# A change to a kernel

A Trainium2 kernel in Tile. Each change is traced through the code before it is run; then its result is given, and at the end why.

## The inputs

From the reference program:

~~~python
D_MODEL = 1024
BATCH = 1
SEQ = 1024
DEPTH = 1
DEC_BATCH = 1
DEC_SEQ = 32
PAST_LEN = 256
CHUNK = 64
GLA_HEADS = 4
GLA_DK = 64
GLA_DV = 128
GLA_LR = 16
GLA_GATE_TAU = 16.0
GDN_HEADS = 4
GDN_DK = 128
GDN_DV = 128
CONV_W = 4
GLA_QK = GLA_HEADS * GLA_DK
GLA_V = GLA_HEADS * GLA_DV
GDN_QK = GDN_HEADS * GDN_DK
GDN_V = GDN_HEADS * GDN_DV
GDN_QKV = 2 * GDN_QK + GDN_V
D_MIX = GLA_V + GDN_V
IN_SIZES = (GLA_QK, GLA_QK, GLA_V, GLA_LR, GLA_V, GDN_QKV, GDN_HEADS, GDN_HEADS, GDN_V)
N_IN = GLA_QK * 2 + GLA_V * 2 + GLA_LR + GDN_QKV + 2 * GDN_HEADS + GDN_V
PEER_HEADS = 8
PEER_QDIM = 256
PEER_HALF = PEER_QDIM // 2
N_KEYS = 128
N_EXPERTS = N_KEYS * N_KEYS
PEER_TOPK = 16
PEER_BLOCK = 256
NORM_EPS = 1e-6
kernel_name = "hymba_gla_gdn_peer_stream_step"
_drawn_inputs = setup_inputs
def setup_inputs(seed: int = 0) -> dict:
    key = jax.random.key(seed)
    ks = jax.random.split(key, 24)
    f32 = jnp.float32
    nrm = lambda k, shape, scale: jax.random.normal(k, shape, f32) * scale
    dt = jnp.exp(jax.random.uniform(ks[12], (DEPTH, GDN_HEADS), f32, math.log(1e-3), math.log(1e-1)))
    return {
        "x_prompt": nrm(ks[0], (BATCH, SEQ, D_MODEL), 1.0),
        "x_sample": nrm(ks[1], (DEC_BATCH, DEC_SEQ, D_MODEL), 1.0),
        "state_gla": nrm(ks[2], (DEPTH, DEC_BATCH, GLA_HEADS, GLA_DK, GLA_DV), 0.1),
        "state_gdn": nrm(ks[3], (DEPTH, DEC_BATCH, GDN_HEADS, GDN_DK, GDN_DV), 0.1),
        "state_gdn_conv": nrm(ks[4], (DEPTH, DEC_BATCH, CONV_W - 1, GDN_QKV), 1.0),
        "norm_mix_w": 1.0 + nrm(ks[5], (DEPTH, D_MODEL), 0.02),
        "w_in": nrm(ks[6], (DEPTH, D_MODEL, N_IN), D_MODEL ** -0.5),
        "gla_w_gk2": nrm(ks[7], (DEPTH, GLA_LR, GLA_QK), GLA_LR ** -0.5),
        "gla_b_gk": nrm(ks[8], (DEPTH, GLA_QK), 0.1),
        "gla_norm_w": 1.0 + nrm(ks[9], (DEPTH, GLA_DV), 0.02),
        "gdn_conv_w": nrm(ks[10], (DEPTH, CONV_W, GDN_QKV), CONV_W ** -0.5),
        "gdn_a_log": jnp.log(jax.random.uniform(ks[11], (DEPTH, GDN_HEADS), f32, 1.0, 16.0)),
        "gdn_dt_bias": jnp.log(jnp.expm1(dt)),
        "gdn_norm_w": 1.0 + nrm(ks[13], (DEPTH, GDN_DV), 0.02),
        "w_out": nrm(ks[14], (DEPTH, D_MIX, D_MODEL), D_MIX ** -0.5),
        "norm_ffn_w": 1.0 + nrm(ks[15], (DEPTH, D_MODEL), 0.02),
        "peer_wq": nrm(ks[16], (DEPTH, D_MODEL, PEER_HEADS * PEER_QDIM), D_MODEL ** -0.5),
        "peer_k1": nrm(ks[17], (DEPTH, PEER_HEADS, N_KEYS, PEER_HALF), PEER_HALF ** -0.5),
        "peer_k2": nrm(ks[18], (DEPTH, PEER_HEADS, N_KEYS, PEER_HALF), PEER_HALF ** -0.5),
        "peer_u": nrm(ks[19], (DEPTH, N_EXPERTS, D_MODEL), D_MODEL ** -0.5),
        "peer_v": nrm(ks[20], (DEPTH, N_EXPERTS, D_MODEL), D_MODEL ** -0.5),
        "norm_final_w": 1.0 + nrm(ks[21], (D_MODEL,), 0.02),
    }
def setup_inputs(seed=0):
    import zlib
    import numpy as np
    out = dict(_drawn_inputs(seed))
    spreads = {}
    factors = {'gla_norm_w': 6.87,
     'gdn_norm_w': 7.304,
     'norm_ffn_w': 8.0,
     'peer_wq': 4.343,
     'peer_k1': 4.385,
     'peer_k2': 4.439,
     'peer_u': 4.698,
     'peer_v': 4.214,
     'norm_final_w': 2.745}
    for name, (base, spread) in spreads.items():
        noise = np.random.default_rng([zlib.crc32(name.encode()), seed]).standard_normal(out[name].shape)
        drawn = base * np.exp(spread * noise) if base else spread * noise
        out[name] = __import__('jax').numpy.asarray(drawn.astype(out[name].dtype))
    for name, factor in factors.items():
        out[name] = (out[name] * factor).astype(out[name].dtype)
    return out
~~~

## The kernel

This version passes the check below. Parts that the changes do not touch are left out, as marked.

~~~python
from contextlib import ExitStack, nullcontext
from itertools import chain
import numpy as np
import concourse.bass as bass
import concourse.tile as tile
from concourse import mybir
from concourse._compat import with_exitstack
from concourse.masks import make_identity
F32 = mybir.dt.float32
F32R = mybir.dt.float32r
I32 = mybir.dt.int32
U8 = mybir.dt.uint8
U16 = mybir.dt.uint16
BF16 = mybir.dt.bfloat16
AF = mybir.ActivationFunctionType
ALU = mybir.AluOpType
AX = mybir.AxisListType
P = 128
D = 1024
KB = D // P
SEQ = 1024
DEC = 32
NT = SEQ // P
EPS = 1e-6
NEG = -3.0e38
TOPK = 16
NCAND = 50
LENS = [16, 8, 5, 4, 3, 2, 2, 2]
OFFS = [0, 16, 24, 29, 33, 36, 38, 40, 42, 43, 44, 45, 46, 47, 48, 49]
PROJ = [[0, 1, "S"], [2, 3, 4], [5, 6, 7]]
GROUPS = [[0], [1, "S"], [2, 3], [4, 5], [6, 7]]
DENSE = [2, 3, 4, 5]
CB = 4
OB = 2
SB = {"s_w2k_128": 9, "s_w1k_256": 4, "s_w1k_64": 6, "s_qh": 2}
COMING = {1: [0, 1], 2: [2, 3]}
CP = 2
BGN = [0, 0, 14, 14, 14, 14, 14, 14, 14]
GORD = [2, 3, 4, 5]
GN = 2
WB = 2
UB = 3
VB = 5
NG = NT + 1 - len(DENSE)
WDB = 3
EARLY = [0, 1, "S"]
SP0 = 2
W2 = 10
TM = 4
GT = 32
def bc(ap, shape):
    return ap.to_broadcast(shape)
@with_exitstack
def layer_kernel(ctx: ExitStack, tc: tile.TileContext, A: dict):
    nc = tc.nc
    mm = nc.tensor.matmul
    const = ctx.enter_context(tc.tile_pool(name="const", bufs=1))
    dram = ctx.enter_context(tc.tile_pool(name="dram", bufs=1, space=bass.MemoryType.DRAM))
    psum = ctx.enter_context(tc.tile_pool(name="psum", bufs=1, space=bass.MemoryType.PSUM))
    gs = ctx.enter_context(tc.tile_pool(name="gs", bufs=1, side="right"))
    rctx = ExitStack()
    rt = rctx.enter_context(tc.tile_pool(name="rt", bufs=1))
    mctx = ExitStack()
    mc = mctx.enter_context(tc.tile_pool(name="mc", bufs=1))
    mx = mctx.enter_context(tc.tile_pool(name="mx", bufs=1))
    nbank = [0]
    def bank(name, stream=None):
        if stream is None:
            nbank[0] += 1
            stream = ("rt", "gla", "rt", "gla", "gdA", "gdB")[nbank[0] % 6]
        return psum.tile([P, 512], F32, name=name, tag=stream, bufs=1 if stream in ("gdA", "gdB") else 2)
    def mixer_tables():
        tc.keep_in_program_order(nc.scalar.preload_act_table_set("natural_log_exp_and_others"))
    mixer_tables()
    ident = const.tile([P, P], F32, name="ident")
    make_identity(nc, ident)
    ones = const.tile([P, P], F32, name="ones")
    nc.gpsimd.memset(ones, 1.0)
    eps = const.tile([P, 1], F32, name="eps")
    nc.vector.memset(eps, EPS)
    tri = mc.tile([P, P], F32, name="tri")
    nc.gpsimd.memset(tri, 1.0)
    nc.gpsimd.affine_select(out=tri, in_=tri, pattern=[[1, P]], base=0, channel_multiplier=-1,
                            compare_op=ALU.is_ge, fill=0.0)
    stc = mc.tile([P, P], F32, name="stc")
    nc.gpsimd.memset(stc, 1.0)
    nc.gpsimd.affine_select(out=stc, in_=stc, pattern=[[-1, P]], base=-1, channel_multiplier=1,
                            compare_op=ALU.is_ge, fill=0.0)
    iota128 = const.tile([P, P], F32, name="iota128")
    nc.gpsimd.iota(iota128, pattern=[[1, P]], base=0, channel_multiplier=0,
                   allow_small_or_imprecise_dtypes=True)
    offs = const.tile([P, 15], F32, name="offs")
    for q in range(15):
        nc.gpsimd.memset(offs[:, q:q + 1], float(OFFS[q + 1]))
    noffs = const.tile([P, 15], F32, name="noffs")
    nc.vector.tensor_scalar(noffs, offs, -1.0, 1.0, op0=ALU.mult, op1=ALU.add)
    def row_bcast(name, src, n, pool):
        t = pool.tile([P, n], F32, name=name)
        nc.sync.dma_start(t, bass.AP(tensor=src.tensor, offset=src.offset, ap=[[0, P], [1, n]]))
        return t
    def ntok(t):
        return DEC if t == "S" else P
    xres, h2d, xdram = {}, {}, {}
    MD = sum(ntok(t) for t in DENSE)
    dcol = {t: i * P for i, t in enumerate(DENSE)}
    h2Td = dram.tile([P, KB, MD], F32, name="h2Td")
    where, d_sm, d_qk, d_cv, d_tm = {}, [], [], [], []
    for g, ts in enumerate(PROJ):
# ... lines 109 to 111 left out
        d_sm.append(dram.tile([64, n], F32, name=f"d_sm{g}"))
        d_qk.append(dram.tile([P, 4, n], F32, name=f"d_qk{g}"))
        d_cv.append(dram.tile([P, 12, n], F32, name=f"d_cv{g}"))
        d_tm.append(dram.tile([3, n, 512], F32, name=f"d_tm{g}"))
    gd = dram.tile([P, P // CB, MD // GT, CB * GT], F32, name="gd")
    def rms_scale(x, n, pool):
        ss = pool.tile([P, 1], F32, name="rs_ss", bufs=3)
        if pool.name == "rt":
            junk = rt.tile([P, D], BF16, name="rs_junk", tag="T")
        elif pool.name == "dv":
            junk = dn.tile([P, D], BF16, name="rs_junk", tag="w", bufs=3)
        else:
            junk = gp.tile([P, D], F32, name="rs_junk", tag="vg", bufs=VB)
        nc.scalar.activation(junk[:n], x, AF.Square, accum_out=ss[:n])
        return inverse_rms(ss, n, pool)
    def inverse_rms(ss, n, pool):
        r = pool.tile([P, 1], F32, name="rs_r", bufs=3)
        nc.scalar.activation(r[:n], ss[:n], AF.Ln, bias=eps[:n], scale=1.0 / D)
        nc.scalar.activation(r[:n], r[:n], AF.Exp, scale=-0.5)
        return r
    def transpose_rows(dst, off, src, n, halves=(0, 1), stream=None):
        for half in halves:
            p = bank("ptr", stream)
            for j in range(4):
                b = (half * 4 + j if len(halves) == 2 else j) * P
                nc.tensor.transpose(p[:, j * P:j * P + n], src[:n, b:b + P],
                                    ident[:n, :n])
            nc.scalar.copy(dst[:, half * 4:half * 4 + 4, off:off + n],
                           p.rearrange("p (j t) -> p j t", j=4)[:, :, :n])
    def col(t):
        return SEQ if t == "S" else t * P
    def split(hi, lo, x):
        nc.scalar.copy(hi, x)
        nc.vector.tensor_tensor(lo, x, hi.bitcast(F32), op=ALU.subtract)
        return hi, lo
    def mm3(out, a, b, first, last, **kw):
        mm(out, a[0], b[0], start=first, stop=False, **kw)
        mm(out, a[1], b[0], start=False, stop=False, **kw)
        mm(out, a[0], b[1], start=False, stop=last, **kw)
    aA, egA, nrA = [], [], []
    for g, ts in enumerate(PROJ):
        aA.append(mc.tile([P, len(ts), 4], F32, name=f"aA{g}"))
        egA.append(mc.tile([P, len(ts), 12], F32, name=f"egA{g}"))
        nrA.append(mc.tile([P, len(ts), 20], F32, name=f"nrA{g}"))
    def pieces(g):
        ts = PROJ[g]
        nf = sum(t != "S" for t in ts)
        return [(0, nf, P)] + [(nf, nf + 1, DEC)] * (nf < len(ts))
    def frame_gates(g, p1, smT, dtb, nexa):
        ni = len(PROJ[g])
        a, eg = aA[g], egA[g]
        sm = p1.tile([P, ni, 8], F32, name="sm")
        if len(pieces(g)) > 1:
            nc.vector.memset(sm, 0.0)
        p = bank("psm", "rt")
        for i0, i1, n in pieces(g):
            for i in range(i0, i1):
                nc.tensor.transpose(p[:n, i * 64:(i + 1) * 64], smT[:64, i * P:i * P + n], ident[:64, :64])
            nc.scalar.copy(sm[:n, i0:i1, :],
                           p[:n, 64 * i0:64 * i1].rearrange("p (i c) -> p i c", c=64)[:, :, 36:44])
        S3 = [P, ni, 4]
        x = p1.tile(S3, F32, name="gx")
        nc.vector.tensor_tensor(x, sm[:, :, 0:4], bc(dtb[:, None, :], S3), op=ALU.add)
        e = p1.tile(S3, F32, name="ge")
        nc.vector.scalar_tensor_tensor(e, x, -1.0, x, op0=ALU.mult, op1=ALU.min)
        nc.scalar.activation(e, e, AF.Exp)
        ib = p1.tile(S3, F32, name="ib")
# ... lines 179 to 184 left out
        for j, m in enumerate((tri, stc, ones)):
            for i0, i1, n in pieces(g):
                o, w = (j * ni + i0) * 4, (i1 - i0) * 4
                r = P if j == 2 else n
                mm(pG[:r, o:o + w], m[:n, :r], a[:n, i0:i1, :], start=True, stop=True)
                nc.scalar.activation(eg[:r, i0:i1, 4 * j:4 * j + 4],
                                     pG[:r, o:o + w].rearrange("p (i h) -> p i h", h=4), AF.Exp)
        return ib
    def frame_norms(g, p1, ss, ib):
        ni = len(PROJ[g])
        nr = nrA[g]
        for i0, i1, n in pieces(g):
            nc.vector.tensor_scalar(ss[:n, i0:i1], ss[:n, i0:i1], EPS, None, op0=ALU.add)
        ln = p1.tile([P, ni, 8], F32, name="lnn")
        nc.scalar.activation(ln, ss, AF.Ln)
# ... lines 200 to 207 left out
    def project(g):
        tiles = PROJ[g]
        ni = len(tiles)
        N = (ni - 1) * P + ntok(tiles[-1])
        first, last = g == 0, g == len(PROJ) - 1
        sample = tiles[-1] == "S"
        streams = ("pv", "pv", "gla", "gla", "rt", "gdA", "gdB") if first else ("pv",)
        turn = [0]
        def pbank(name):
            turn[0] += 1
            return bank(name, streams[turn[0] % len(streams)])
        xin = []
        for t in tiles:
            x = rt.tile([P, D], F32, name="x", tag="xr", bufs=2)
            nc.sync.dma_start(x[:ntok(t)], A["xs"] if t == "S" else A["xp"][t * P:(t + 1) * P, :])
            xin.append(x)
            if t == tiles[0]:
                nmix = rt.tile([P, D], F32, name="nmix", tag="wqb", bufs=4)
                nc.sync.dma_start(nmix, bass.AP(tensor=A["nmix"].tensor, offset=A["nmix"].offset, ap=[[0, P], [1, D]]))
        hh = p1.tile([P, KB, 3 * P], F32R, name="hh")
        hl = p1.tile([P, KB, 3 * P], F32R, name="hl")
        def chunk(src):
            w = rt.tile(list(src.shape), F32, name="w", tag="wqb", bufs=4)
            nc.sync.dma_start(w, src)
            wh = p1.tile(list(src.shape), F32R, name="wh", tag="wh", bufs=WB)
            wl = p1.tile(list(src.shape), F32R, name="wl", tag="wl", bufs=WB)
            return split(wh, wl, w)
        for i, t in enumerate(tiles):
            n, x = ntok(t), xin[i]
            ss = p1.tile([P, 1], F32, name="ss", bufs=2)
            junk = rt.tile([P, D], BF16, name="rs_junk", tag="T")
# ... lines 239 to 251 left out
        def by_channel(src):
            p = pbank("pcm")
            for kh in range(2):
                w = chunk(src[kh])
                for a, b in ((w[0], hh), (w[0], hl), (w[1], hh)):
                    for k in range(4):
                        mm(p[:, :N], a[:, k], b[:, kh * 4 + k, :N], start=b is hh and a is w[0] and kh + k == 0,
                           stop=a is w[1] and kh * 4 + k == KB - 1)
            return p
        def row_tile():
            return p1.tile([P, 3 * P], F32, name="row", bufs=2)
        if first:
            cw = pk["cw"] = p1.tile([P, 12, 4], F32, name="cw")
            nc.sync.dma_start(cw, A["convw"])
            pk["gw"] = p1.tile([P, 2, P], F32, name="gw")
# ... lines 267 to 269 left out
            pk["hist"] = p1.tile([P, 12, 3], F32, name="hist")
            nc.vector.memset(pk["hist"], 0.0)
            pk["tails"] = p1.tile([P, 12, 3], F32, name="tails")
# ... lines 273 to 284 left out
        ss = p1.tile([P, ni, 8], F32, name="ssn")
# ... lines 286 to 288 left out
        def norms():
            b, sq = sqs.pop(0)
            pn = bank("pn", "rt")
            for i, t in enumerate(tiles):
                n, o = ntok(t), i * P + (3 if t == "S" else 0)
                mm(pn[:n, i:i + 1], sq[:, o:o + n], ones[:, 0:1], start=True, stop=True)
            for i0, i1, n in pieces(g):
                nc.scalar.copy(ss[:n, i0:i1, b], pn[:n, i0:i1])
            if b == 7:
                frame_norms(g, p1, ss, ib)
        for u in range(16):
            p = by_channel(A["win_c"][u])
            if len(sqs) > (0 if u < 12 else -1) and sqs:
                norms()
            if u < 4:
# ... lines 304 to 308 left out
            b = u - 4
            nf = N - DEC if sample else N
            L = N + 3 if sample else N
            ci = p1.tile([P, 3 * P + 3], F32, name="ci", bufs=1)
# ... lines 313 to 326 left out
            if b < 8:
                sq = p1.tile([P, 3 * P], F32, name="sq", bufs=1)
# ... lines 329 to 334 left out
        for u in range(6):
            c, hf = divmod(u, 2)
            acc = [pbank("ptm") for _ in range((ni + 1) // 2)]
            ps = [acc[i // 2][:, (i % 2) * 256:(i % 2) * 256 + 256] for i in range(ni)]
            for kh in range(4):
                w = chunk(A["win_t"][u, kh])
                for ws, hs in ((w[0], (hh, hl)), (w[1], (hh,))):
                    for i, t in enumerate(tiles):
                        n = ntok(t)
                        for k in range(2):
                            for h in hs:
                                mm(ps[i][:n], h[:, kh * 2 + k, i * P:i * P + n], ws[:, k],
                                   start=kh == 0 and k == 0 and ws is w[0] and h is hh and i % 2 == 0,
                                   stop=ws is w[1] and kh * 2 + k == KB - 1, skip_group_check=True)
                yield None
            os = []
            for i, t in enumerate(tiles):
                n = ntok(t)
                o = p1.tile([P, 256], F32, name="o", bufs=OB)
# ... lines 354 to 368 left out
    def inputs(t):
        n = ntok(t)
        g, c0 = where[t][0], where[t][1] * P
        sml = mtile(t, [64, n], "sml", bufs=2)
        nc.sync.dma_start(sml, d_sm[g][:, c0:c0 + n])
        nc.vector.memset(sml[32:33], 1.0)
        qk = mtile(t, [P, 4, n], "qk", bufs=2)
        nc.sync.dma_start(qk, d_qk[g][:, :, c0:c0 + n])
        cv = mtile(t, [P, 12, n], "cv", bufs=2)
        nc.sync.dma_start(cv, d_cv[g][:, :, c0:c0 + n])
        mixT[t] = rt.tile([P, KB, n], F32, name="mixT", tag="mixS" if t == "S" else "mixT", bufs=1 if t == "S" else 3)
        return gdn_free(t, cv), gla(t, qk, sml[:33])
    def by_token(t, c):
        n = ntok(t)
        g, c0 = where[t][0], where[t][1] * P
        x = mx.tile([P, 512], F32, name=f"tm{c}", tag="tm", bufs=TM)
        nc.sync.dma_start(x[:n], d_tm[g][c, c0:c0 + n, :])
        return x
    def mtile(t, shape, name, tag=None, bufs=1):
        if t != "S":
            return mx.tile(shape, F32, name=name, tag=tag or name, bufs=bufs)
        tag = "s_" + (f"{tag}_{int(np.prod(shape[1:]))}" if tag in ("w1k", "w2k") else name)
        return sp.tile(shape, F32, name=name, tag=tag, bufs=SB.get(tag, 1))
    def out_proj(tiles):
        for t in tiles:
            xres[t] = rt.tile([P, D], F32, name="xr", bufs=2)
            nc.sync.dma_start(xres[t][:ntok(t)], A["xs"] if t == "S" else A["xp"][t * P:(t + 1) * P, :])
        for half in range(8):
            w = rt.tile([P, KB, P], F32, name="wch", tag="wqb", bufs=4)
# ... lines 398 to 406 left out
        for t in tiles:
            n = ntok(t)
            xdram[t] = dram.tile([n, D], F32, name=f"xd_{t}")
            nc.sync.dma_start(xdram[t], xres[t][:n])
    def route(tiles):
        offs = {}
        N = 0
# ... lines 414 to 416 left out
        h2T = rt.tile([P, KB, N], F32, name="h2T", bufs=1)
        nffn = rt.tile([P, D], F32, name="nffn", tag="wqb", bufs=4)
        nc.sync.dma_start(nffn, bass.AP(tensor=A["nffn"].tensor, offset=A["nffn"].offset, ap=[[0, P], [1, D]]))
        for t in tiles:
# ... lines 421 to 427 left out
            else:
                h2d[t] = dram.tile([n, D], F32, name=f"h2d_{t}")
                nc.sync.dma_start(h2d[t], h2[:n])
        vt = {t: rt.tile([P, 16, 16], F32, name="vt", bufs=2) for t in tiles}
        it = {t: rt.tile([P, 16, 16], U16, name="it", bufs=2) for t in tiles}
        for b in range(16):
            w = rt.tile([P, KB + 1, P], F32, name="wqb", tag="wqb", bufs=4)
# ... lines 435 to 438 left out
            qb = rt.tile([P, N], F32, name="qb", bufs=2)
# ... lines 440 to 444 left out
            for i, t in enumerate(tiles):
                n = ntok(t)
                sc = rt.tile([P, P], F32, name="sc", bufs=2)
                nc.scalar.copy(sc[:n], ps[:n, i * P:(i + 1) * P])
                sc2 = rt.tile([P, P], F32, name="sc2", bufs=2)
                nc.vector.max(vt[t][:n, b, 0:8], sc[:n])
                nc.vector.max_index(it[t][:n, b, 0:8], vt[t][:n, b, 0:8], sc[:n])
                nc.vector.match_replace(sc2[:n], vt[t][:n, b, 0:8], sc[:n], NEG)
                nc.vector.max(vt[t][:n, b, 8:16], sc2[:n])
                nc.vector.max_index(it[t][:n, b, 8:16], vt[t][:n, b, 8:16], sc2[:n])
            yield None
            if tiles == GROUPS[0] and (b + 1) % (16 // SP0) == 0:
                h = (b + 1) // 2
                yield from select(tiles[0], vt[tiles[0]], it[tiles[0]], h - 8 // SP0, h)
        if tiles != GROUPS[0]:
            chosen.extend((t, vt[t], it[t]) for t in tiles)
    def routing(tiles):
        yield from out_proj(tiles)
        yield from route(tiles)
    def gla(t, qk, glrT):
# ... lines 465 to 467 left out
        if t == "S":
            S = mtile(t, [P, 2, P], "s1_S", tag="w1k", bufs=8)
            nc.sync.dma_start(S, A["sgla"].rearrange("(c two) d e -> (two d) c e", two=2))
        else:
            S = S1["P"]
# ... lines 473 to 484 left out
        G = mtile(t, [P, 2, n], "G", tag="w1k", bufs=8)
# ... lines 486 to 501 left out
        for lv in range(-1, n.bit_length() - 1):
            if lv < 0:
                qh, kh = qk[:, 0:2], qk[:, 2:4]
            else:
                s = 1 << lv
                E = mtile(t, [P, 2, n], "E", tag="w1k", bufs=8)
# ... lines 508 to 541 left out
        mix = head_norm(n, oh, None, g1, sp.tile([P, 512], F32, name="s_mix") if t == "S" else None)
# ... lines 543 to 551 left out
        if t == "S":
            nc.sync.dma_start(A["o_gla_s"].rearrange("(c two) d e -> (two d) c e", two=2), S)
        transpose_rows(mixT[t], 0, mix, n, halves=[0], stream=st)
    def head_norm(n, o, rq, gate, mix=None):
        which = "A" if rq is None else "B"
        if mix is None:
            mix = mx.tile([P, 512], F32, name="mix")
        ss = mx.tile([P, 4], F32, name="hn_ss" + which, bufs=1)
        junk = mx.tile([P, P], F32, name="hn_junk" + which)
        for h in range(4):
            nc.scalar.activation(junk[:n], o[h], AF.Square, accum_out=ss[:n, h:h + 1])
        if rq is not None:
            nc.vector.tensor_tensor(ss[:n], ss[:n], rq[:n, 4:8], op=ALU.mult)
        nc.scalar.activation(ss[:n], ss[:n], AF.Ln, bias=eps[:n], scale=1.0 / 128)
        nc.scalar.activation(ss[:n], ss[:n], AF.Exp, scale=-0.5)
        if rq is not None:
            nc.vector.tensor_tensor(ss[:n], ss[:n], rq[:n, 0:4], op=ALU.mult)
        for h in range(4):
# ... lines 570 to 573 left out
    def gdn_free(t, cv):
# ... lines 575 to 592 left out
        LT = mtile(t, [P, 4, n], "LT", tag="w2k", bufs=W2)
# ... lines 594 to 600 left out
        QK = mtile(t, [P, 4, n], "QK", tag="w2k", bufs=W2)
        nc.vector.tensor_tensor(QK[:n], pq[:n, :4 * n].rearrange("p (h t) -> p h t", h=4), dec[:n], op=ALU.mult)
        def v3(p):
            return p[:n, :4 * n].rearrange("p (h t) -> p h t", h=4)
        X = mtile(t, [P, 4, n], "X", tag="w2k", bufs=W2)
        XT = mtile(t, [P, 4, n], "XT", tag="w2k", bufs=W2)
        idb = bc(ident[:n, None, :n], [n, 4, n])
        nlv = n.bit_length() - 1
        for lv in range(nlv):
            if lv == 0:
                ML = mtile(t, [P, 4, n], "ML", tag="w2k", bufs=W2)
# ... lines 612 to 624 left out
            nc.vector.tensor_tensor(T1[:n], v3(p1), bc(lmt[:n, lv, None, :n], [n, 4, n]), op=ALU.mult)
            def blk(x, half):
                return x.rearrange("p (b x) -> p b x", x=2 * s)[:, :, half * s:(half + 1) * s]
            def upd(x, p, half):
                xv = x[:n].rearrange("p h (b x) -> p (h b) x", x=2 * s)[:, :, half * s:(half + 1) * s]
                nc.vector.tensor_tensor(xv, xv, p[:n, :2 * n].rearrange("p (c x) -> p c x", x=s), op=ALU.subtract)
# ... lines 631 to 634 left out
            if lv < nlv - 1:
                for h in range(4):
                    mm(p3[:n, h * w:(h + 1) * w], XT[:n, h, :], blk(T1[:n, h, :], 0), start=True, stop=True)
            for h in range(4):
                mm(p2[:n, h * w:(h + 1) * w], T1[:n, h, :], blk(XT[:n, h, :], 1), start=True, stop=True)
            if lv < nlv - 1:
                upd(X, p3, 0)
# ... lines 642 to 644 left out
    def gdn_state(t):
        n = ntok(t)
        if t == "S":
            S = mx.tile([P, 4, P], F32, name="s2_S", tag="w2k", bufs=W2)
            nc.sync.dma_start(S, A["sgdn"].rearrange("h d e -> d h e"))
        else:
            S = S2["P"]
# ... lines 652 to 658 left out
        kt = mx.tile(H4, F32, name="kt", tag="w2k", bufs=W2)
# ... lines 660 to 664 left out
        vy = mx.tile(H4, F32, name="vy", tag="w2k", bufs=W2)
# ... lines 666 to 676 left out
        py = bank("py", "gdB")
        for h in range(4):
            mm(py[:n, h * P:(h + 1) * P], XT[:n, h, :], ry[:n, h, :], start=True, stop=True)
        z = mx.tile(H4, F32, name="z", tag="w2k", bufs=W2)
        nc.vector.tensor_tensor(z[:n], py[:n].rearrange("p (h d) -> p h d", h=4), bc(nbr2[:n, :, None], [n, 4, P]),
                                op=ALU.mult)
        zd = mx.tile(H4, F32, name="zd", tag="w2k", bufs=W2)
# ... lines 684 to 688 left out
        o = mx.tile([P, 512], F32, name="od", tag="w2k", bufs=W2)
# ... lines 690 to 708 left out
        yield None
        transpose_rows(mixT[t], 0, o, n, halves=[1], stream="gdB")
    def select(t, vt, it, h0=0, h1=8):
        n, H = ntok(t), h1 - h0
        hs = slice(h0, h1)
        v4 = vt.rearrange("p (h two) k -> p h two k", two=2)[:n, hs]
        i4 = it.rearrange("p (h two) k -> p h two k", two=2)[:n, hs]
        ca = rt.tile([P, 8, NCAND], F32, name="ca")
        for q in range(8):
            ln, of = LENS[q], OFFS[q]
            nc.vector.tensor_tensor(ca[:n, :H, of:of + ln], bc(v4[:, :, 0, q:q + 1], [n, H, ln]),
                                    v4[:, :, 1, 0:ln], op=ALU.add)
        nc.vector.tensor_tensor(ca[:n, :H, 42:50], v4[:, :, 0, 8:16], bc(v4[:, :, 1, 0:1], [n, H, 8]), op=ALU.add)
        scv = rt.tile([P, 8, 16], F32, name="scv")
        pos = rt.tile([P, 8, 16], U16, name="pos")
        yield None
        for h in range(H):
            ca2 = rt.tile([P, NCAND], F32, name="ca2", bufs=2)
            nc.vector.max(scv[:n, h, 0:8], ca[:n, h, :])
            nc.vector.max_index(pos[:n, h, 0:8], scv[:n, h, 0:8], ca[:n, h, :])
            nc.vector.match_replace(ca2[:n], scv[:n, h, 0:8], ca[:n, h, :], NEG)
            nc.vector.max(scv[:n, h, 8:16], ca2[:n])
            nc.vector.max_index(pos[:n, h, 8:16], scv[:n, h, 8:16], ca2[:n])
            if h % 2:
                yield None
        sc = scv[:n, :H]
        posf = rt.tile([P, 8, 16], F32, name="posf")[:n, :H]
        nc.vector.tensor_copy(posf, pos[:n, :H])
        S3 = [n, H, 16]
        M = rt.tile([P, 15, P], U8, name="M")[:n, :, :H * 16]
        for q in range(15):
            nc.scalar.activation(M[:, q, :], posf.rearrange("p h k -> p (h k)"), AF.Relu, bias=noffs[:n, q:q + 1])
        M4 = M.rearrange("p q (h k) -> p q h k", h=H)
        yield None
        if h0 == 0:
            pool = rt if t in DENSE else gs
            picked[t] = [rt.tile([P, P], U16, name="i1", bufs=len(DENSE)), rt.tile([P, P], U16, name="i2", bufs=len(DENSE)),
                         pool.tile([P, P], F32, name="gate", bufs=len(DENSE) if t in DENSE else NG)]
        i1, i2, g3 = [x.rearrange("p (h k) -> p h k", h=8)[:n, hs] for x in picked[t][:3]]
        nc.scalar.copy(i1, bc(i4[:, :, 0, 0:1], S3))
        base = rt.tile([P, 8, 16], F32, name="base")[:n, :H]
        nc.vector.memset(base, 0.0)
        for q in range(1, 16):
            nc.vector.copy_predicated(i1, M4[:, q - 1], bc(i4[:, :, 0, q:q + 1], S3))
            if q < 8:
                nc.vector.copy_predicated(base, M4[:, q - 1], bc(offs[:n, q - 1:q, None], S3))
            if q % 4 == 0:
                yield None
        nc.vector.tensor_tensor(base, posf, base, op=ALU.subtract)
        q2 = rt.tile([P, 8, 16], U16, name="q2")[:n, :H]
        nc.vector.scalar_tensor_tensor(q2, posf, float(OFFS[8]), base, op0=ALU.is_lt, op1=ALU.mult)
        T = rt.tile([P, 8, 16, 8], U16, name="T")[:n, :H]
        nc.scalar.copy(T, bc(i4[:, :, 1, None, 0:8], [n, H, 16, 8]))
        for w in (8, 4, 2, 1):
            bit = rt.tile([P, 8, 16], U16, name="bit", bufs=2)[:n, :H]
            nc.vector.tensor_scalar(bit, q2, w, None, op0=ALU.bitwise_and)
            nc.vector.copy_predicated(T[:, :, :, 0:w], bc(bit[:, :, :, None], [n, H, 16, w]),
                                      bc(i4[:, :, 1, None, 8:16], [n, H, 16, 8]) if w == 8 else T[:, :, :, w:2 * w])
        nc.scalar.copy(i2, T[:, :, :, 0])
        if t not in DENSE:
            row_numbers(t, hs)
        yield None
        nc.vector.tensor_tensor(g3, sc, bc(sc[:, :, 0:1], S3), op=ALU.subtract)
        nc.scalar.activation(g3, g3, AF.Exp)
        gsum = rt.tile([P, 8], F32, name="gsum")[:n, :H]
        nc.vector.tensor_reduce(out=gsum, in_=g3, axis=AX.X, op=ALU.add)
        nc.vector.reciprocal(gsum, gsum)
        nc.vector.tensor_tensor(g3, g3, bc(gsum[:, :, None], S3), op=ALU.mult)
        yield None
        if h1 == 8:
            sel[t] = picked[t] if t in DENSE else prepare_rows(t)
    def selecting(wait=False):
        while chosen or (wait and running[0]):
            if chosen:
                yield from select(*chosen.pop(0))
            else:
                yield None
    def mark_end():
        running[0] = False
        yield None
    def gate_matrix(t):
        i1, i2, gate = sel[t]
        n = ntok(t)
        ff = gx.tile([P, 2, P], F32, name="ff")
        nc.scalar.copy(ff[:n, 0, :], i1[:n])
        nc.scalar.copy(ff[:n, 1, :], i2[:n])
        p = bank("pgt", "gla")
        for i, x in enumerate((ff[:n, 0, :], ff[:n, 1, :], gate[:n])):
            nc.tensor.transpose(p[:, i * n:(i + 1) * n], x, ident[:n, :n])
        fw = gx.tile([P, 3, P], F32, name="gmf")
        nc.scalar.copy(fw[:, :, :n], p[:, :3 * n].rearrange("p (a t) -> p a t", a=3))
        f1, f2, gT = [fw[:, i, :] for i in range(3)]
        for ch in range(n // GT):
            st = gx.tile([P, P, GT], F32, name="gst", bufs=2)
            for q in range(GT // 4):
                t0 = ch * GT + q * 4
                Aq = gx.tile([P, 4, P], F32, name="gA", tag="gab", bufs=6)
                Bq = gx.tile([P, 4, P], F32, name="gB", tag="gab", bufs=6)
                nc.vector.tensor_tensor(Bq, bc(iota128[:, None, :], [P, 4, P]), bc(f2[:, t0:t0 + 4, None], [P, 4, P]),
                                        op=ALU.is_equal)
                nc.vector.tensor_tensor(Aq, bc(iota128[:, None, :], [P, 4, P]), bc(f1[:, t0:t0 + 4, None], [P, 4, P]),
                                        op=ALU.is_equal)
                for j in range(4):
                    nc.scalar.activation(Aq[:, j, :], Aq[:, j, :], AF.Copy, scale=gT[:, t0 + j:t0 + j + 1])
                pm = bank("pgm", ("gla", "gdA", "gla", "gdB")[q % 4])
                for j in range(4):
                    mm(pm[:, j * P:(j + 1) * P], Aq[:, j, :], Bq[:, j, :], start=True, stop=True)
                nc.scalar.copy(st[:, :, q * 4:q * 4 + 4].rearrange("p i t -> p t i"),
                               pm.rearrange("p (t i) -> p t i", t=4))
                yield None
            nc.sync.dma_start(gd[:, :, dcol[t] // GT + ch, :], st.rearrange("p (g c) t -> p g (c t)", c=CB))
    def dense_in():
        M = MD
        hl = dn.tile([P, KB, M], F32R, name="hl")
        hh = dn.tile([P, KB, M], F32R, name="hh")
        hp = []
        for kb in range(KB):
            hx = dn.tile([P, M], F32, name="hx", tag="w", bufs=3)
            nc.sync.dma_start(hx, h2Td[:, kb, :])
            hp.append(split(hh[:, kb, :], hl[:, kb, :], hx))
        return hp
    def dense(hp):
        M = MD
        vrows = A["v"].rearrange("(a b) d -> b a d", b=P)
        for j in range(P // CB):
            G = dv.tile([P, M // GT, CB, GT], F32, name="G", bufs=2)
            if j > 0:
                nc.sync.dma_start(G, gd[:, j].rearrange("p c (b f) -> p c b f", b=CB))
            ws, vs = [], []
            for b in range(CB):
                blk = j * CB + b
                ux = dv.tile([P, KB, P], F32, name="ux", tag="vx", bufs=4)
                (nc.scalar if blk < 1 else nc.sync).dma_start(ux, A["ut"][blk])
                uh = dv.tile([P, KB, P], F32R, name="uh", bufs=2)
                ul = dv.tile([P, KB, P], F32R, name="ul", bufs=2)
                with tc.high_priority() if blk < 1 else nullcontext():
                    u = split(uh, ul, ux)
                w = dn.tile([P, M], F32, name="w", bufs=3)
                pD = bank("pD", "rt")
                for kb in range(KB):
                    mm3(pD, (u[0][:, kb, :], u[1][:, kb, :]), hp[kb], kb == 0, kb == KB - 1)
                nc.scalar.activation(w, pD, AF.Gelu_apprx_tanh)
                if blk == P - 1:
                    mixer_tables()
                if j == 0 and b == 0:
                    nc.sync.dma_start(G, gd[:, j].rearrange("p c (b f) -> p c b f", b=CB))
                w3 = w.rearrange("p (c f) -> p c f", f=GT)
                nc.vector.tensor_tensor(w3, w3, G[:, :, b, :], op=ALU.mult)
                wh = dv.tile([P, M], F32R, name="wh", bufs=CB)
                wl = dv.tile([P, M], F32R, name="wl", bufs=CB)
                ws.append(split(wh, wl, w))
                vx = dv.tile([P, D], F32, name="vx", tag="vx", bufs=4)
                nc.sync.dma_start(vx, vrows[blk])
                vh = dv.tile([P, D], F32R, name="vh", bufs=CB)
                vl = dv.tile([P, D], F32R, name="vl", bufs=CB)
                vs.append(split(vh, vl, vx))
            if j == 0:
                acc = [dv.tile([P, D], F32, name=f"acc{t}") for t in DENSE]
                for t, a in zip(DENSE, acc):
                    nc.sync.dma_start(a, xdram[t])
            for ti in range(len(DENSE)):
                for half in range(2):
                    p = bank("pV", ("gla", ("gdA", "gdB")[ti % 2])[half])
                    cs = slice(half * 512, (half + 1) * 512)
                    ts_ = slice(ti * P, (ti + 1) * P)
                    for b in range(CB):
                        mm3(p, [x[:, ts_] for x in ws[b]], [x[:, cs] for x in vs[b]], b == 0, b == CB - 1)
                    nc.vector.tensor_tensor(acc[ti][:, cs], acc[ti][:, cs], p, op=ALU.add)
        nf = dv.tile([P, D], F32, name="nfD", tag="vx", bufs=4)
        load_nfin(nf)
        for t, a in zip(DENSE, acc):
            final_norm(a, dv, nf)
            nc.sync.dma_start(A["yp"][t * P:(t + 1) * P, :], a)
    def load_nfin(dst):
        nc.sync.dma_start(dst, bass.AP(tensor=A["nfin"].tensor, offset=A["nfin"].offset, ap=[[0, P], [1, D]]))
    def final_norm(x, pool, nf):
        r = rms_scale(x, P, pool)
        nc.vector.scalar_tensor_tensor(x, x, r, nf, op0=ALU.mult, op1=ALU.mult)
    def idx_of(ap):
        return bass.IndirectOffsetOnAxis(ap=ap, axis=0)
    def row_numbers(t, hs):
        if hs.start == 0:
            picked[t] += [rt.tile([P, P], F32, name="ef"), gs.tile([P, P], I32, name="ei", bufs=NG)]
        i1, i2, _, ef, ei = [x[:ntok(t), hs.start * 16:hs.stop * 16] for x in picked[t]]
        nc.vector.scalar_tensor_tensor(ef, i1, 128.0, i2, op0=ALU.mult, op1=ALU.add)
        nc.vector.tensor_copy(ei, ef)
    def prepare_rows(t):
        _, _, gate, ef, ei = picked[t]
        n = ntok(t)
        eiT = gs.tile([P, P], I32, name="eiT", bufs=NG)
        pe = bank("pe", "rt")
        nc.tensor.transpose(pe[:, :n], ef[:n], ident[:n, :n])
        nc.vector.tensor_copy(eiT[:, :n], pe[:, :n])
        if t == "S":
            ei, gate = spread(ei, "eiS", I32), spread(gate, "gateS", F32)
        return ei, eiT, gate
    def spread(x, name, dtype):
        y = gs.tile([P, DEC], dtype, name=name)
        for c in range(4):
            nc.sync.dma_start(y[c * DEC:(c + 1) * DEC], x[:DEC, c * DEC:(c + 1) * DEC])
        return y
    def u_phase(t, ei, eiT, gate):
        act = gs.tile([P, P], F32, name="act", bufs=2)
        h2 = ge.tile([P, D], F32, name="h2", bufs=1)
        slots = DEC if t == "S" else P
        if t == "S":
            for c in range(4):
                nc.sync.dma_start(h2[c * DEC:(c + 1) * DEC], h2d[t])
        else:
            nc.sync.dma_start(h2, h2d[t])
        yield None
        for k in range(slots):
            e = t == 0 or k % 4 < 3
            g = (ge if e else gp).tile([P, D], F32, name="ug", bufs=UB if e else 1)
            nc.gpsimd.indirect_dma_start(out=g, out_offset=None, in_=A["u"], in_offset=idx_of(ei[:, k:k + 1]))
# ... lines 924 to 926 left out
        with tc.high_priority():
            nc.scalar.activation(act[:, :slots], act[:, :slots], AF.Gelu_apprx_tanh)
            if t in EARLY:
                mixer_tables()
            nc.vector.tensor_tensor(act[:, :slots], act[:, :slots], gate[:, :slots], op=ALU.mult)
            wT = gs.tile([P, P], F32, name="wT", bufs=2)
            pw = bank("pw", "pv")
            if t == "S":
                for c in range(4):
                    cs = slice(c * DEC, (c + 1) * DEC)
                    mm(pw[cs, :DEC], act[:, :DEC], ident[:, cs], start=True, stop=True, tile_position=(0, c * DEC))
            else:
                nc.tensor.transpose(pw[:, :P], act, ident)
            nc.scalar.copy(wT[:, :ntok(t)], pw[:, :ntok(t)])
        ready[t] = eiT, wT
    def v_phase(t, more):
# ... lines 943 to 946 left out
        for r in range(ns):
            wd = gp.tile([P, 4, 32], F32, name="wd", bufs=WDB)
# ... lines 949 to 951 left out
            for c in range(4):
                tok = c * ns + r
                own = (r * 4 + c) % (VB + UB + 1)
                if more and own >= VB:
                    g = (ge if own < VB + UB else gp).tile([P, D], F32, name="ug", bufs=UB if own < VB + UB else 1)
                else:
                    g = gp.tile([P, D], F32, name="vg", bufs=VB)
# ... lines 959 to 962 left out
            def product(half, c):
                return mm(pv[half][c * 32:(c + 1) * 32, :], wd[:, c, :], vs[c][:, half * 512:(half + 1) * 512],
                          start=(r == 0), stop=(r == ns - 1), tile_position=(0, c * 32), skip_group_check=True)
            with tc.issue_after(product(0, 3).ins):
                for half in range(2):
                    for c in range(3 + half):
                        product(half, c)
        x = gp.tile([P, D], F32, name="xf", tag="vg", bufs=VB)
# ... lines 971 to 979 left out
        nf = gp.tile([P, D], F32, name="nf", tag="vg", bufs=VB)
# ... lines 981 to 987 left out
    def urgent(gen):
        while True:
            with tc.high_priority():
                if next(gen, 0) == 0:
                    return
            yield None
    def some(gen, n, pace=1):
        while n is None or n > 0:
            for _ in range(pace):
                if next(gen, 0) == 0:
                    return
            n = n and n - 1
            yield None
    def values(t, more):
        return urgent(v_phase(t, more))
    def weave(*gens):
        gens = [g for g in gens if g is not None]
        while gens:
            for g in list(gens):
                if next(g, 0) == 0:
                    gens.remove(g)
    ready = {}
    p1ctx = ExitStack()
    p1 = p1ctx.enter_context(tc.tile_pool(name="p1", bufs=1))
    spctx = ExitStack()
    sp = spctx.enter_context(tc.tile_pool(name="sp", bufs=1, side="right"))
    weave(project(0))
    lmt = mc.tile([P, 7, P], BF16, name="lmt")
    lm0 = mc.tile([P, P], F32, name="lm0")
    lmw = mc.tile([P, P], F32, name="lmw", tag="eps2")
    lmu = mc.tile([P, 8, P], U8, name="lmu")
    nc.gpsimd.memset(lmt, 1.0)
    for i in range(7):
# ... lines 1021 to 1024 left out
        for dst, pats in ((lm, (([[-2 * s, nb], [0, 2], [0, s]], 0, 1),
# ... lines 1026 to 1030 left out
            v = dst.rearrange("p (n h s) -> p n h s", n=nb, h=2)
            for pat, base, cm in pats:
                nc.gpsimd.affine_select(out=v, in_=v, pattern=pat, base=base, channel_multiplier=cm,
                                        compare_op=ALU.is_ge, fill=0.0)
        nc.vector.tensor_copy(lmu[:, i, :], lm)
    nc.vector.tensor_copy(lmu[:, 7, :], ident)
    gk2 = mc.tile([33, 256], F32, name="gk2")
# ... lines 1038 to 1041 left out
    S1["P"] = mc.tile([P, 2, P], F32, name="s1_P")
    S2["P"] = mc.tile([P, 4, P], F32, name="s2_P")
    nc.gpsimd.memset(S1["P"], 0.0)
    nc.gpsimd.memset(S2["P"], 0.0)
    sel, picked, mixT = {}, {}, {}
    gdn_pending = {}
    behind, chosen = iter(()), []
    coming = {k: project(g) for g, ks in COMING.items() for k in ks[:1]}
    for g, ks in COMING.items():
        for k in ks[1:]:
            coming[k] = coming[ks[0]]
    for k in range(NT + 1):
        parts = [selecting(), some(behind, BGN[k])]
        if k in coming:
            last = coming[k] is not coming.get(k + 1)
            parts.append(some(coming[k], None if last else 13, 1 if not last else CP))
        if k:
            parts.append(gdn_state(k - 1) if k != 2 else chain(gdn_state(1), gdn_state("S")))
        if k == 0:
            free_s, gla_s = inputs("S")
        if k < NT:
            parts += inputs(k)
        if k < 2:
            parts.append((free_s, gla_s)[k])
        weave(*parts)
        if k == 2:
            spctx.close()
            ge = ctx.enter_context(tc.tile_pool(name="ge", bufs=1, side="right", reuse_waits="tile"))
        if k in coming and last and k + 1 not in coming:
            p1ctx.close()
            gp = ctx.enter_context(tc.tile_pool(name="gp", bufs=1, side="right", reuse_waits="tile"))
        for g in GROUPS:
            if k and max(t for t in g if t != "S") == k - 1:
                if g is GROUPS[0]:
                    with tc.high_priority():
                        weave(routing(g))
                        weave(selecting())
                else:
                    behind = chain(behind, routing(g))
    nc.sync.dma_start(A["o_gla_p"].rearrange("(c two) d e -> (two d) c e", two=2), S1["P"])
    nc.sync.dma_start(A["o_gdn_p"].rearrange("h d e -> d h e"), S2["P"])
    mctx.close()
    gx = rctx.enter_context(tc.tile_pool(name="gx", bufs=1, reuse_waits="tile"))
    dn = ctx.enter_context(tc.tile_pool(name="dn", bufs=1, side="right", reuse_waits="tile"))
    running = [True]
    gms = chain(*(gate_matrix(t) for t in GORD[:GN]))
    weave(selecting(True), chain(behind, mark_end()), gms)
    weave(selecting(), chain(gms, *(gate_matrix(t) for t in GORD[GN:])))
    hp = dense_in()
    rctx.close()
    dv = ctx.enter_context(tc.tile_pool(name="dv", bufs=1, reuse_waits="tile"))
    dense(hp)
    prev = None
    for t in [t for g in GROUPS for t in g if t not in DENSE]:
        weave(values(prev, False) if prev is not None else None, u_phase(t, *sel[t]))
        prev = t
    weave(values(prev, True))
OUTS = dict(yp=(SEQ, D), ys=(DEC, D), o_gla_p=(4, 64, 128), o_gdn_p=(4, 128, 128), o_conv_p=(128, 12, 3),
            o_gla_s=(4, 64, 128), o_gdn_s=(4, 128, 128), o_conv_s=(128, 12, 3))
def prepare(x_prompt, x_sample, state_gla, state_gdn, state_gdn_conv, norm_mix_w, w_in, gla_w_gk2, gla_b_gk,
            gla_norm_w, gdn_conv_w, gdn_a_log, gdn_dt_bias, gdn_norm_w, w_out, norm_ffn_w, peer_wq, peer_k1,
            peer_k2, peer_u, peer_v, norm_final_w):
# ... lines 1104 to 1106 left out
    def rows(m):
        return m.reshape(KB, P, m.shape[1]).transpose(1, 0, 2)
    wc = np.concatenate([gq, gk, dqkv, gv, gg, dz], 1)
    wsm = np.zeros((D, P), w.dtype)
    wsm[:, 0:16], wsm[:, 36:40], wsm[:, 40:44] = glr, da, db
    def parts(m, k):
        return rows(m).reshape(P, KB // k, k, m.shape[1]).transpose(1, 0, 2, 3)
    win_c = np.stack([parts(wc[:, i:i + P], 4) for i in range(0, 2048, P)])
    win_t = np.stack([parts(wc[:, i:i + 256], 2) for i in range(2048, 3584, 256)])
# ... lines 1116 to 1119 left out
    return dict(
# ... lines 1121 to 1129 left out
        wq=np.stack([np.concatenate([rows(wqm[:, b * P:(b + 1) * P]), k12[:, b:b + 1]], 1) for b in range(16)]),
        ut=np.asarray(peer_u)[0].reshape(P, P, KB, P).transpose(1, 3, 2, 0),
        u=np.asarray(peer_u)[0], v=np.asarray(peer_v)[0])
def kernel(**inputs):
# ... lines 1134 to 1137 left out
    for name, a in prepare(**inputs).items():
        a = np.ascontiguousarray(a)
        arrays[name] = a
        A[name] = nc.dram_tensor(name, a.shape, mybir.dt.from_np(a.dtype), kind="ExternalInput").ap()
    for name, shape in OUTS.items():
        A[name] = nc.dram_tensor(name, shape, F32, kind="ExternalOutput").ap()
    with tile.TileContext(nc, schedule_with_timeline_sim=True) as tc:
        layer_kernel(tc, A)
    r = run_bass_kernel_spmd(nc, [arrays], core_ids=[0]).results[0]
    def conv(a):
        return np.ascontiguousarray(a.transpose(2, 1, 0)).reshape(1, 1, 3, 1536)
# ... lines 1149 to 1151 left out
~~~

## The check

Each version is built for the chip and then run in the instruction-level simulator with its race detector on. The run must end, and the outputs must be finite and agree with the reference within bounds. A version can fail by a data race, a semaphore race, a deadlock, NaN or inf, wrong values, a read of memory that it has not written, or a refusal by the build. The simulator fills memory that was never written with NaN and refuses most reads of bytes that still belong to an earlier tile. Tile gives a tile its slot at its first write; tiles of one tag take their slots in the order in which the code first writes them, while other ready work may be reordered; a deadlock over slots is found when the kernel is built.

## Change 1, to the kernel above

~~~diff
--- before.py
+++ after.py
@@ -35,6 +35,7 @@
 SB = {"s_w2k_128": 9, "s_w1k_256": 4, "s_w1k_64": 6, "s_qh": 2}
 COMING = {1: [0, 1], 2: [2, 3]}
 CP = 2
+AHEAD = 2
 BGN = [0, 0, 14, 14, 14, 14, 14, 14, 14]
 GORD = [2, 3, 4, 5]
 GN = 2
@@ -60,6 +61,13 @@
     gs = ctx.enter_context(tc.tile_pool(name="gs", bufs=1, side="right"))
     rctx = ExitStack()
     rt = rctx.enter_context(tc.tile_pool(name="rt", bufs=1))
+    for w, dt, tag, bufs in ((D, F32, "xr", 2), (KB * P + P, F32, "wqb", 4), (KB * DEC, F32, "mixS", 1),
+                             (KB * P, F32, "mixT", 3), (KB * 2 * P, F32, "h2T", 1), (2 * P, F32, "qb", 2),
+                             (D, BF16, "T", 1), (256, F32, "vt", 2), (256, U16, "it", 2), (8 * NCAND, F32, "ca", 1),
+                             (P, F32, "scv", 1), (P, U16, "pos", 1), (NCAND, F32, "ca2", 2), (P, F32, "posf", 1),
+                             (15 * P, U8, "M", 1), (P, U16, "i1", len(DENSE)), (P, U16, "i2", len(DENSE)),
+                             (P, F32, "base", 1), (P, U16, "q2", 1), (P, U16, "bit", 2), (P, F32, "ef", 1)):
+        rt.tile([P, w], dt, name=tag, tag=tag, bufs=bufs)
     mctx = ExitStack()
     mc = mctx.enter_context(tc.tile_pool(name="mc", bufs=1))
     mx = mctx.enter_context(tc.tile_pool(name="mx", bufs=1))
@@ -778,8 +786,10 @@
         if h1 == 8:
             sel[t] = picked[t] if t in DENSE else prepare_rows(t)
     def selecting(wait=False):
-        while chosen or (wait and running[0]):
-            if chosen:
+        def ahead():
+            return chosen and chosen[0][0] not in GROUPS[-1]
+        while ahead() or (wait and running[0]):
+            if ahead():
                 yield from select(*chosen.pop(0))
             else:
                 yield None
@@ -829,6 +839,7 @@
         return hp
     def dense(hp):
         M = MD
+        acc = []
         vrows = A["v"].rearrange("(a b) d -> b a d", b=P)
         for j in range(P // CB):
             G = dv.tile([P, M // GT, CB, GT], F32, name="G", bufs=2)
@@ -841,13 +852,16 @@
                 (nc.scalar if blk < 1 else nc.sync).dma_start(ux, A["ut"][blk])
                 uh = dv.tile([P, KB, P], F32R, name="uh", bufs=2)
                 ul = dv.tile([P, KB, P], F32R, name="ul", bufs=2)
-                with tc.high_priority() if blk < 1 else nullcontext():
+                if blk == 0:
+                    acc += [dv.tile([P, D], F32, name=f"acc{t}") for t in DENSE]
+                with tc.high_priority() if blk < AHEAD else nullcontext():
                     u = split(uh, ul, ux)
                 w = dn.tile([P, M], F32, name="w", bufs=3)
                 pD = bank("pD", "rt")
-                for kb in range(KB):
-                    mm3(pD, (u[0][:, kb, :], u[1][:, kb, :]), hp[kb], kb == 0, kb == KB - 1)
-                nc.scalar.activation(w, pD, AF.Gelu_apprx_tanh)
+                with tc.high_priority() if blk < AHEAD else nullcontext():
+                    for kb in range(KB):
+                        mm3(pD, (u[0][:, kb, :], u[1][:, kb, :]), hp[kb], kb == 0, kb == KB - 1)
+                    nc.scalar.activation(w, pD, AF.Gelu_apprx_tanh)
                 if blk == P - 1:
                     mixer_tables()
                 if j == 0 and b == 0:
@@ -863,7 +877,6 @@
                 vl = dv.tile([P, D], F32R, name="vl", bufs=CB)
                 vs.append(split(vh, vl, vx))
             if j == 0:
-                acc = [dv.tile([P, D], F32, name=f"acc{t}") for t in DENSE]
                 for t, a in zip(DENSE, acc):
                     nc.sync.dma_start(a, xdram[t])
             for ti in range(len(DENSE)):
@@ -1086,8 +1099,9 @@
     running = [True]
     gms = chain(*(gate_matrix(t) for t in GORD[:GN]))
     weave(selecting(True), chain(behind, mark_end()), gms)
-    weave(selecting(), chain(gms, *(gate_matrix(t) for t in GORD[GN:])))
+    weave(chain(gms, *(gate_matrix(t) for t in GORD[GN:])))
     hp = dense_in()
+    weave(chain(*(select(*c) for c in chosen)))
     rctx.close()
     dv = ctx.enter_context(tc.tile_pool(name="dv", bufs=1, reuse_waits="tile"))
     dense(hp)
~~~

### Trace

1. The hunks, in order.
   - `AHEAD = 2`: a host constant.
   - 21 `rt.tile([P, w], dt, name=tag, tag=tag, bufs=bufs)` calls directly after pool `rt` opens. They name tags early; no instruction writes these tiles.
   - `selecting`: a local `ahead()` stops at entries whose tile is in `GROUPS[-1]`, that is [6, 7].
   - `dense`: `acc` begins empty. The four `acc{t}` tiles are requested at blk 0 instead of after j = 0. The splits of blk 0 and 1, and their `mm3` and Gelu on bank `pD` (PSUM tag "rt"), get high priority.
   - Driver: `selecting()` leaves the second weave, and `weave(chain(*(select(*c) for c in chosen)))` is added between `dense_in()` and `rctx.close()`.

2. The early tags: does any disagree in size or count with its later user?
   - "xr" is D floats ×2, as `x` and `xr`. "wqb" is 1024 + 128 = 1152 floats ×4; route's [P, KB+1, P] is 1152.
   - "mixS" is 8·32 ×1 and "mixT" 8·128 ×3, as in `inputs`. "h2T" is 8·256, where the widest group is two full tiles, N = 256. "qb" is 256 ×2.
   - "T" is 1024 BF16 = 2048 bytes; select's [8,16,8] U16 is 1024·2 = 2048, and `rs_junk` matches.
   - "vt" and "it" are 256 ×2; "ca" 8·50 = 400; "scv", "pos", "posf", "base", "q2" 128 each; "ca2" 50 ×2; "M" 15·128 bytes; "i1" and "i2" 128 ×4; "bit" 128 ×2; "ef" 128.
   - Every pair agrees, so `rt` does not grow; only the order of tags inside it is fixed.
   - Loop names `w`, `dt`, `tag`, `bufs` become locals of `layer_kernel`. The printed nested functions that use `w` or `tag` assign their own, so no printed closure picks up the wrong value.

3. Does an early tile that is never written hold a slot and starve its tag, for example "h2T" with one buffer? A slot is given at the first write, and these tiles have none. No read names them either, so no NaN comes from them. The first-write rule closes it.

4. `ahead()` by hand. `chosen` is appended in group order: 1, "S", 2, 3, 4, 5, 6, 7.
   - Tile 0 never enters, because `if tiles != GROUPS[0]` excludes it and route selects it directly.
   - During the k loop no entry is 6 or 7: `routing([6, 7])` is chained only at k = 8, after that trip's weave.
   - In `weave(selecting(True), chain(behind, mark_end()), gms)`, selecting takes 4 and 5. Once the head is 6, `ahead()` is false and the generator yields None while `running[0]` holds. `mark_end` clears it, and selecting ends with `chosen` = [6, 7].
   - If `mark_end` comes first with 4 at the head, `ahead()` is still true, so 4 and 5 are finished. The loop terminates both ways.

5. Who reads `sel` early? `gate_matrix` reads `sel[t]` for 2, 3, then 4, 5. The second weave starts after the first is exhausted, so `sel[4]` and `sel[5]` exist. For 2 and 3 the host order of earlier selections does not change, since only 6 and 7 were held back. `sel[6]` and `sel[7]` are first read at `u_phase(t, *sel[t])` after `dense`; the new weave has set them through `prepare_rows`. No missing name here.

6. Slots of the late selects. "vt" has two: `vt[6]` takes the slot of `vt[4]` after select(4), which does not depend on `vt[6]`. "i1" runs 0, 1, S, 2, 3, 4, 5, 6, 7 over four slots, so `i1[6]` takes that of tile 2 and `i1[7]` that of tile 3. Their last reader is `gate_matrix`, `nc.scalar.copy(ff[:n, 0, :], i1[:n])`, now written in the code before select(6). For "gate" in `gs`, the users are 0, 1, S, 6, 7: five, with NG = 9 − 4 = 5. "ef" has one slot: `ef[7]` follows the transpose into `pe` of tile 6. No cycle appears among these.

7. PSUM tag "rt", two banks. The code writes `pe` of 6, `pe` of 7, then `pD` of blk 0, 1 and on. Can high priority put `pD` 0 before `pe` 6 and lock up? First writes of a tag keep code order, so `pD` 0 follows both `pe` tiles. Each `pe` is released by `nc.vector.tensor_copy(eiT[:, :n], pe[:, :n])`, and select(6) and select(7) use no `dv` tile and no `pD`. The arrow goes one way, from select to dense. The Trainium skill's PSUM page says a collision between engines is an error rather than a stall; here each bank changes hands through Tile's release wait, and each `pD` group starts with `kb == 0` in its own bank.

8. Pool `dv` over `rt`. `rctx.close()` comes after the new weave in the code, and `reuse_waits="tile"` makes each `dv` tile wait on the `rt` tiles beneath it. Layout by tag, if placed in request order:
   - `dv`: "G" 2·8 KiB to 16 KiB, "vx" 4·4 to 32, "uh" 2·4 to 40, "ul" to 48, then `acc` 4·4 to 64.
   - `rt`: "xr" 8192, "wqb" 18432, "mixS" 1024, "mixT" 12288, "h2T" 8192, "qb" 2048: 50176 bytes, 49 KiB. The select temporaries follow: "T" 2048, "vt" 2048, "it" 1024, "ca" 1600 and others, up to roughly 63 KiB at "ef".
   - So they lie under `acc`, not under blk 0's `ux`, `uh`, `ul`.
   
   `acc` is first written by `nc.sync.dma_start(a, xdram[t])` at the end of j = 0, and must wait for select(7). Nothing in select waits for `acc`. Even with another placement, the wait would again run from dense to select.

9. Could a high-priority ScalarE instruction block select in the strict FIFO? The ACT-queue load of `ux` and blk 0's split need the release of older `rt` tiles and `hp`; the Gelu needs `pD`, which step 7 places after `pe` 7. That transpose needs `ef`, so the ScalarE copies feeding it precede the Gelu by dependence. Remaining select work after `row_numbers`, such as `nc.scalar.activation(g3, g3, AF.Exp)`, may fall either side of it without being an input to it.

10. Is the activation table right when Gelu and Exp interleave? `mixer_tables()` is only a preload. The Trainium skill's ScalarE page says a function absent from the active set gives wrong results without fault, but that a load is normally placed before every activation that needs one. Interleaving costs loads, not values.

11. The `acc` names: `acc += [...]` runs once, at blk == 0, and `zip(DENSE, acc)` writes each before `tensor_tensor(acc[ti]...)` adds to it. `pD` and `w` keep their sequence, with "w" at three buffers shared with `hx`. New operands: none of a new kind. Parts of `route`, `u_phase` and `out_proj` are left out; no changed line depends on an unseen one.

12. Nothing found fails. The riskiest new access is `dv` taking `rt` bytes while select(6) and select(7) may still run; `reuse_waits="tile"` with `rctx.close()` after their code closes it, and no wait leads back from select to dense. A residual risk is a slot-order cycle under the new priorities. The forecast is that the version passes.

Verdict before the run: it passes the check (chance of passing: 83 in 100).

### Result

The version passed the check.

## Why change 1 passed

A near version deadlocked:

~~~text
DeadlockException: Deadlock detected!
Tile base_15599 (needed by I-15600, InstMemset from kernel.py::758) is waiting for a slot of tag 'base' (without tag= or offset=, a tile's tag is its name) of pool 'rt' (bufs=1); all of that tag's slots are held by base_15585.
Tile ca_15437 (needed by I-15438, InstTensorTensor from kernel.py::727) is waiting for a slot of tag 'ca' (without tag= or offset=, a tile's tag is its name) of pool 'rt' (bufs=1); all of that tag's slots are held by ca_15425.
[cut]
~~~

From that version to this one:

~~~diff
--- before.py
+++ after.py
@@ -36,5 +36,5 @@
 COMING = {1: [0, 1], 2: [2, 3]}
 CP = 2
-AHEAD = 0
+AHEAD = 2
 BGN = [0, 0, 14, 14, 14, 14, 14, 14, 14]
 GORD = [2, 3, 4, 5]
@@ -1102,5 +1102,5 @@
     weave(chain(gms, *(gate_matrix(t) for t in GORD[GN:])))
     hp = dense_in()
-    weave(*(select(*c) for c in chosen))
+    weave(chain(*(select(*c) for c in chosen)))
     rctx.close()
     dv = ctx.enter_context(tc.tile_pool(name="dv", bufs=1, reuse_waits="tile"))
~~~

The easiest place to break is the order in which select(6) and select(7) are written. Both use single-slot `rt` tags such as "ca" and "base", and share two "ca2" slots. `weave(chain(*(select(*c) for c in chosen)))` writes all of select(6) first. Each single-slot tile of 7 then waits only for work of 6 that needs nothing from 7.

The near version had `weave(*(select(*c) for c in chosen))`, which alternates at every yield. In code order, the writes of 7's ca stand before the head loop of 6, which reads 6's ca. Heads 0 and 1 of 6, then heads 0 and 1 of 7, then head 2 of 6 ask for "ca2". Head 2's `match_replace` of 6, a reader of its ca, must follow head 0's of 7, which needs the ca of 7, which waits for the ca of 6: a cycle.

The message gives `ca_15437` waiting on `ca_15425`, and the numbers fit these two: nine writes of ca and the tiles `scv` and `pos` stand between them in the code; the "base" wait, likely downstream, has the same form. The "ca2" link comes from the code, as the message is cut. `AHEAD` also differs, and no run separates it, but the named tiles belong to select. The deciding rule is the stated Tile one: slots are given at first write, in code order within a tag.

On a chip. No chip run of this version is shown, and a pass in the simulator leaves that open.

The trace in hindsight. The forecast was right. One detail is false: step 9 says that blk 0's split needs `hp`, but `split(uh, ul, ux)` reads only `ux`, and `hp` is first read by `mm3`; its conclusion does not rest on that. The recounts hold: 21 early tiles, 50176 bytes through "qb", five "gate" users. Steps 4 to 7 carried the verdict: `chosen` ends as [6, 7], `sel` is set before its readers, and the two `pe` tiles precede `pD`. The gap is in step 6: it tested "vt", "i1", "gate" and "ef" but never "ca", "ca2" or "base", where `chain` in place of plain arguments keeps the build alive. Step 8 rested on an assumed placement but gave an argument that did not need it. The pass settles step 12's residual doubt about a slot cycle under the new priorities, for the build only.

To carry over. When a change writes two instances of a generator that uses single-slot tags, check whether they are chained or interleaved, and follow each tag's first-write order against the readers that must release the earlier tile.
